# A change to a kernel

A Trainium2 kernel in raw Bass. Each change is traced through the code before it is run; then its result is given, and at the end why.

## The inputs

From the reference program:

~~~python
D_MODEL = 1024
BATCH = 1
SEQ = 512
DEPTH = 1
ATTN_HEAD_DIM = 64
ATTN_WIDTH = D_MODEL // 2
ATTN_HEADS = ATTN_WIDTH // ATTN_HEAD_DIM
GLA_HEADS = 4
GLA_VAL_WIDTH = D_MODEL // 2
GLA_KEY_WIDTH = GLA_VAL_WIDTH // 2
GLA_DK = GLA_KEY_WIDTH // GLA_HEADS
GLA_DV = GLA_VAL_WIDTH // GLA_HEADS
GLA_GATE_RANK = 16
GLA_TAU = 16.0
GLA_CHUNK = 64
MIX_WIDTH = ATTN_WIDTH + GLA_VAL_WIDTH
IN_SPLITS = (ATTN_WIDTH, ATTN_WIDTH, ATTN_WIDTH,
             GLA_KEY_WIDTH, GLA_KEY_WIDTH, GLA_VAL_WIDTH, GLA_VAL_WIDTH, 2 * GLA_GATE_RANK)
IN_WIDTH = sum(IN_SPLITS)
DILATED_BRANCHES = ((128, 1), (512, 4), (2048, 16))
HALF_SPAN = 64
T5_BUCKETS = 32
T5_MAX_DISTANCE = 1024
NEG_INF = -1e30
N_EXPERTS = 32
TOP_K = 4
D_FF = D_MODEL
SWIGLU_LIMIT = 7.0
SWIGLU_ALPHA = 1.702
MOE_BLOCK = 128
NORM_EPS = 1e-5
kernel_name = "hybrid_dilated_attn_gla_moe_encoder"
_drawn_inputs = setup_inputs
def setup_inputs(seed: int = 0) -> dict:
    key = jax.random.key(seed)
    ks = jax.random.split(key, 20)
    f32 = jnp.float32
    nrm = lambda k, shape, s: jax.random.normal(k, shape, f32) * s
    return {
        "x": nrm(ks[0], (BATCH, SEQ, D_MODEL), 1.0),
        "norm1_g": 1.0 + nrm(ks[1], (DEPTH, D_MODEL), 0.02),
        "w_in": nrm(ks[2], (DEPTH, D_MODEL, IN_WIDTH), D_MODEL ** -0.5),
        "rel_bias": nrm(ks[3], (T5_BUCKETS, ATTN_HEADS), 0.5),
        "gla_wg_fwd": nrm(ks[4], (DEPTH, GLA_GATE_RANK, GLA_KEY_WIDTH), GLA_GATE_RANK ** -0.5),
        "gla_bg_fwd": nrm(ks[5], (DEPTH, GLA_KEY_WIDTH), 0.1),
        "gla_wg_bwd": nrm(ks[6], (DEPTH, GLA_GATE_RANK, GLA_KEY_WIDTH), GLA_GATE_RANK ** -0.5),
        "gla_bg_bwd": nrm(ks[7], (DEPTH, GLA_KEY_WIDTH), 0.1),
        "gla_norm_g": 1.0 + nrm(ks[8], (DEPTH, GLA_VAL_WIDTH), 0.02),
        "w_out": nrm(ks[9], (DEPTH, MIX_WIDTH, D_MODEL), MIX_WIDTH ** -0.5),
        "norm2_g": 1.0 + nrm(ks[10], (DEPTH, D_MODEL), 0.02),
        "router_w": nrm(ks[11], (DEPTH, D_MODEL, N_EXPERTS), D_MODEL ** -0.5),
        "router_b": nrm(ks[12], (DEPTH, N_EXPERTS), 0.01),
        "moe_w1": nrm(ks[13], (DEPTH, N_EXPERTS, D_MODEL, 2 * D_FF), D_MODEL ** -0.5),
        "moe_b1": nrm(ks[14], (DEPTH, N_EXPERTS, 2 * D_FF), 0.01),
        "moe_w2": nrm(ks[15], (DEPTH, N_EXPERTS, D_FF, D_MODEL), D_FF ** -0.5),
        "moe_b2": nrm(ks[16], (DEPTH, N_EXPERTS, D_MODEL), 0.01),
        "final_g": 1.0 + nrm(ks[17], (D_MODEL,), 0.02),
    }
def setup_inputs(seed=0):
    import zlib
    import numpy as np
    out = dict(_drawn_inputs(seed))
    spreads = {}
    factors = {'moe_b1': 8.0, 'moe_b2': 8.0, 'final_g': 2.874}
    for name, (base, spread) in spreads.items():
        noise = np.random.default_rng([zlib.crc32(name.encode()), seed]).standard_normal(out[name].shape)
        drawn = base * np.exp(spread * noise) if base else spread * noise
        out[name] = __import__('jax').numpy.asarray(drawn.astype(out[name].dtype))
    for name, factor in factors.items():
        out[name] = (out[name] * factor).astype(out[name].dtype)
    return out
~~~

## The kernel

This version passes the check below. Parts that the changes do not touch are left out, as marked.

~~~python
from contextlib import ExitStack
import numpy as np
import concourse.bass as bass
from concourse import mybir
F32 = mybir.dt.float32
I32 = mybir.dt.int32
U32 = mybir.dt.uint32
ALU = mybir.AluOpType
ACT = mybir.ActivationFunctionType
AX = mybir.AxisListType
P = 128
D, SEQ = 1024, 512
NT, NK = SEQ // P, D // P
# ... lines 14 to 22 left out
E, TOPK, FF = 32, 4, 1024
NF = FF // P
LIMIT, ALPHA = 7.0, 1.702
SLOTS = 96
GR = 32
NG = SLOTS // GR
NJ = P // GR
# ... lines 30 to 32 left out
OV_COLS = E * THR
COLS = E + OV_COLS + 1
PAD = 4096
NEG = -1e30
REL = 1024
TW = SEQ + 3 * P
CI, CU, CO, CIO = 0, 128, 256, 384
# ... lines 40 to 46 stand in the diff
    i = np.arange(SLOTS)
    return GR * (i // GR) + 8 * (i % 4) + i % GR // 4
def shape_constants():
    cf, cl = np.zeros((P, NCF), np.float32), np.zeros((P, NG * P), np.float32)
    p = np.arange(P)
    cf[:, CI:CI + P] = np.eye(P)
    cf[:, CU:CU + P] = np.triu(np.ones((P, P)), 1)
    cf[:, CO:CO + P] = 1.0
    cf[:, CIO:CTH] = np.arange(E)
# ... lines 56 to 61 stand in the diff
    s, c = np.arange(P)[:, None], np.arange(P)[None, :]
    same = s // CH == c // CH
    ci = np.zeros((P, 2 * P), np.int32)
    ci[:, 0:P] = same & (s <= c)
    ci[:, P:2 * P] = same & (s >= c)
    rel = (SEQ - 1) - np.arange(REL)
# ... lines 68 to 124 left out
def encoder_block(nc, x, norm1_g, norm2_g, bg_f, bg_b, gla_g, w_in, rel_bias, wg_f, wg_b, w_out, router_w, router_b,
                  w1, b1, w2, b2, final_g, const_f, const_late, const_i, const_rel, out):
    ctx = ExitStack()
    def sem(name):
        return ctx.enter_context(nc.semaphore(name))
    SIZE = 53208
    RING = 40960
    mem = ctx.enter_context(nc.sbuf_tensor("mem", [P, SIZE], F32))
    def view(at, *shape, parts=P, dt=F32):
        n = int(np.prod(shape))
        assert at + n <= SIZE
        a = mem[0:parts, at:at + n]
        if dt is not F32:
            a = a.bitcast(dt)
        if len(shape) == 2:
            a = a.rearrange("p (a b) -> p a b", a=shape[0])
        if len(shape) == 3:
            a = a.rearrange("p (a b c) -> p a b c", a=shape[0], b=shape[1])
        if len(shape) == 4:
            a = a.rearrange("p (a b c d) -> p a b c d", a=shape[0], b=shape[1], c=shape[2])
        return a
    W1 = [view(16384 * q, NK, 2 * FF) for q in range(2)]
    W2 = view(32768, NF, D)
# ... lines 148 to 164 left out
    ST = view(o_ga, 4, NCH, DV)
# ... lines 166 to 172 left out
    def take(n):
        nonlocal at
        at += n
        return at - n
# ... lines 177 to 184 left out
    MSUM = [view(take(E), E) for _ in range(2)]
    JUNK2 = view(take(512), 512)
    FST, RK = view(take(TOPK), TOPK), view(take(1), 1)
    assert at <= o_ks, at
    X = view(RING, NT, D)
    o_l = RING
# ... lines 191 to 197 stand in the diff
    JUNK = view(o_t, D)
    ABS = [view(o_t + 512 * q, 2, 2, P) for q in range(2)]
    HN = [view(o_t + D * q, D) for q in range(2)]
    HT = [view(o_t + 2048 + NK * P * q, NK, P) for q in range(2)]
    XG = view(o_t, NG, D // NJ)
    XT = view(o_t + 768, NG, NK, GR)
    at = o_t + 4096
    OH0 = [view(at + 2 * COLS * (t % NG) + 2 * E + SLOTS * (t // NG), SLOTS) for t in range(NT)]
    SEL = [view(at + 2 * COLS * g + 2 * E + 2 * SLOTS, P) for g in range(NG)]
    TAB = view(at, NG, COLS, 2)
    TABI = view(take(2 * NG * COLS), NG, COLS, 2, dt=I32)
    T96 = view(take(2 * E), 2 * E, parts=SLOTS)
    CMP = view(take(E * THR), E, THR)
    NB, BE = view(take(E), E), view(take(E), E)
    PAIR = view(take(HALF), HALF, parts=GR)
# ... lines 213 to 225 stand in the diff
    AV = view(o_av, NT, 512)
    MSK = view(o_av, 2, 512)
    o_wg, o_zt, o_gz = take(512), take(512), take(256)
    WGt, ZT = view(o_wg, 2, 256), view(o_zt, SEQ)
    win["gz"] = view(o_gz, NK, 32)
# ... lines 231 to 237 stand in the diff
    VT = view(take(NV), NV)
    EG = view(take(32), 4, NCH)
    ssq = view(take(NT * 2), NT, 2)
    st4 = view(take(NT), NT)
    st16 = view(take(16), NT, HG)
    mx4, den4, rden = (view(take(16), 4, NT) for _ in range(3))
# ... lines 244 to 247 left out
    g4 = view(take(NT), NT)
    RA = view(take(NT * TOPK), NT * TOPK)
# ... lines 250 to 257 stand in the diff
    o_pay = take(NT * TOPK * 2)
    PAY, PAYI = view(o_pay, NT, TOPK, 2), view(o_pay, NT, TOPK, 2, dt=I32)
    DST = view(take(NT * TOPK), NT * TOPK, dt=I32)
    OVC = view(take(TOPK * THR), TOPK, THR)
    OV, SA, NO = (view(take(TOPK), TOPK) for _ in range(3))
    EMAP = view(take(64), 64, parts=1, dt=I32)
    CMAP = view(take(64), 64, parts=1, dt=I32)
    PAIRS = view(take(3), 3, parts=1, dt=I32)
    assert at <= o_ci + 2 * P, at
# ... lines 267 to 280 stand in the diff
    tab_d = nc.dram_tensor("tab_d", [SLOTS * OV_COLS, 2], I32)
    jobs = pre_jobs()
    index = {name: j for j, (name, _, _) in enumerate(jobs)}
    emptied, before = [], []
    count, last = {"v": 0, "a": 0}, {}
    for j, (_, e, b) in enumerate(jobs):
# ... lines 287 to 292 left out
    def bank_of(name):
        return bank[jobs[index[name]][2]]
# ... lines 295 to 309 left out
    s_ms = sem("pool_memset")
    ch_v, ch_a = sem("vector_chain"), sem("scalar_chain")
    s_var, s_sq, s_sd = sem("variance_ready"), sem("squares_summed"), sem("root_taken")
# ... lines 313 to 326 left out
    s_tabr, s_acc0 = sem("table_ready"), sem("residual_stored")
    s_emap, s_cmap, s_pay = sem("block_count_ready"), sem("block_maps_ready"), sem("overflow_entries_ready")
    s_tz, s_ov, s_ovl = sem("overflow_table_zero"), sem("overflow_stored"), sem("overflow_loaded")
# ... lines 330 to 335 stand in the diff
    s_oh0, s_g2q = sem("first_onehot_ready"), sem("norm2_quarters_loaded")
    s_b1, s_b1p = sem("b1_loaded"), sem("b1_spread")
    s_hf, s_sig, s_act = sem("hidden_full"), sem("sigmoid_ready"), sem("act_ready")
    s_gi, s_gc, s_si = sem("glu_input_ready"), sem("gates_copied"), sem("rows_ready")
    s_at, s_yf, s_yn = sem("act_t_ready"), sem("y_full"), sem("y_ready")
    s_b2, s_b2p, s_yb = sem("b2_loaded"), sem("b2_spread"), sem("y_with_b2_ready")
    s_yl = [sem(f"sum{t}_loaded") for t in range(NT)]
    s_fin, s_out, s_fg, s_sum = sem("final_ready"), sem("out_stored"), sem("final_g_loaded"), sem("final_root_inverted")
    s_row, s_vl, s_ohl = sem("token_row_loaded"), sem("last_tokens_copied"), sem("last_onehot_ready")
# ... lines 345 to 351 stand in the diff
        return engine.value_load(PAIRS[0:1, n:n + 1], min_val=(2, E // 2 - 1, E // 2 - 3)[n], max_val=E // 2 + HALF)
    block = ctx.enter_context(nc.Block())
    @block.sync
    def _(sp):
# ... lines 356 to 364 left out
        sp.dma_start(CF[:, P:NCF], const_f[:, P:NCF]).then_inc(s_const, 16)
# ... lines 366 to 374 left out
        sp.dma_start(G2, bass.AP(norm2_g.tensor, 0, [[0, P], [1, D]])).then_inc(s_rw, 16)
        sp.dma_start(RB, bass.AP(router_b.tensor, 0, [[0, P], [1, E]])).then_inc(s_rw, 16)
# ... lines 377 to 380 left out
        def static_w2(f, e):
            sp.dma_start(W2[:, 4 * f:4 * f + 4, :],
                         w2[e].rearrange("(p f) n -> p f n", f=NF)[:, 4 * f:4 * f + 4, :]).then_inc(s_w2[f], 16)
# ... lines 384 to 389 left out
        for j in range(NJ):
            sp.dma_start(G2Q[GR * j:GR * (j + 1), :], bass.AP(norm2_g.tensor, j * (D // NJ), [[0, GR], [1, D // NJ]])).then_inc(s_g2q, 16)
        for g in range(NG):
# ... lines 393 to 399 stand in the diff
            quarter = slice(512 * t, 512 * (t + 1))
            sp.dma_start(W1[1][:, NK - 2:NK, quarter],
# ... lines 402 to 404 left out
            sp.wait_ge(s_hn, t + 1)
            sp.dma_start(hn_d[t * P:(t + 1) * P, :], HN[t % 2]).then_inc(s_hst[t], 16)
# ... lines 407 to 412 stand in the diff
        def load_w1(q, k, e):
            sp.dma_start(W1[q][:, 2 * k:2 * k + 2, :],
                         w1[bass.ds(e, 1), :, :].rearrange("e (p k) n -> (e p) k n", k=NK)[:, 2 * k:2 * k + 2, :]
                         ).then_inc(s_w1[q][k], 16)
        def load_w2(f, e):
            sp.dma_start(W2[:, 4 * f:4 * f + 4, :],
                         w2[bass.ds(e, 1), :, :].rearrange("e (p f) n -> (e p) f n", f=NF)[:, 4 * f:4 * f + 4, :]
                         ).then_inc(s_w2[f], 16)
        def reload(i, q, place):
            e1 = sp.value_load(EMAP[0:1, bass.ds(2 * i + (q + 1), 1)], min_val=0, max_val=E - 1)
            e2 = sp.value_load(EMAP[0:1, bass.ds(2 * i + (q + 2), 1)], min_val=0, max_val=E - 1)
            for k in range(NK // 2 + 1):
                if k == place:
                    for f in range(2):
                        sp.wait_ge(s_used, 2 * USES * i + (USES * q + NK // 2 + f + 1))
                        load_w2(f, e1)
                if k < NK // 2:
                    if k < place:
                        sp.wait_ge(s_used, 2 * USES * i + (USES * q + k + 1))
                    load_w1(q, k, e2)
        early = loaded(sp, N_EARLY)
        with sp.Fori(0, early) as i:
            for q in range(2):
                reload(i, q, NK // 2)
            sp.wait_ge(s_cmap, 2)
# ... lines 438 to 440 left out
        sp.wait_ge(s_used, 2 * USES * pairs + NK // 2)
        sp.dma_start(ROW, bass.AP(const_rel.tensor, 33 * REL, [[0, P], [1, SEQ]])).then_inc(s_row, 16)
        sp.dma_start(FG, bass.AP(final_g.tensor, 0, [[0, P], [1, D]])).then_inc(s_fg, 16)
        e1 = sp.value_load(EMAP[0:1, bass.ds(2 * pairs + 1, 1)], min_val=0, max_val=E - 1)
# ... lines 445 to 451 stand in the diff
            sp.wait_ge(s_fin, t + 1)
            sp.dma_start(out[t * P:(t + 1) * P, :], XF[:, t, :]).then_inc(s_out, 16)
        sp.wait_ge(s_out, 16 * NT)
    @block.tensor
    def _(pe):
# ... lines 457 to 462 left out
        def full(name, ins):
            assert index[name] == done[0], (name, jobs[done[0]])
            done[0] += 1
            ins.then_inc(bank_full, 1)
# ... lines 467 to 594 left out
        def gla_out(t):
# ... lines 596 to 603 left out
            parts = [(d, half) for d in range(2) for half in range(2)
# ... lines 605 to 731 left out
            full(("x0", r // 2), first_tokens(u, r))
        b = begin(("rep",))
# ... lines 734 to 740 stand in the diff
            for j in range(NJ):
# ... lines 742 to 754 stand in the diff
        def expert(i, q, groups):
            pe.wait_ge(s_xt, 2 * NG * i + (NG * q + NG))
            for k in range(NK - LATE):
                if k % 2 == 0:
                    pe.wait_ge(s_w1[q][k // 2], 16 * i + 16)
                for r in range(groups):
                    m = hidden(q, r, k)
                if k % 2:
                    m.then_inc(s_used, 1)
            pe.wait_ge(s_w1[q][NK // 2 - 1], 16 * i + (16 + 16 * (NT - 1) * q))
            for r in range(groups):
                for k in range(NK - LATE, NK):
                    m = hidden(q, r, k)
                    if r == groups - 1 and k % 2 and (groups == NG or k < NK - 1):
                        m.then_inc(s_used, 1)
                if r < NG - 1:
# ... lines 771 to 791 stand in the diff
        with pe.Fori(0, full_pairs) as i:
            expert(i, 0, NG)
            expert(i, 1, NG)
        with pe.Fori(full_pairs, pairs + 1) as i:
# ... lines 796 to 819 stand in the diff
        pool.memset(held, 0.0).then_inc(s_ms, 1)
        pool.memset(EPSt, EPS).then_inc(s_ms, 1)
        pool.memset(DUM, 1.0).then_inc(s_ms, 1)
        pool.memset(RX, 1.0).then_inc(s_ms, 1)
        pool.memset(WGt, 0.0).then_inc(s_ms, 1)
        pool.wait_ge(s_ms, 5)
# ... lines 826 to 829 left out
        pool.memset(MSK, 1.0).then_inc(s_ms, 1)
        pool.wait_ge(s_ms, 6)
        pool.memset(MSK[:, 0, bass.ds(0, NCH, CH)], 0.0).then_inc(s_ms, 1)
        pool.memset(MSK[:, 1, bass.ds(CH - 1, NCH, CH)], 0.0).then_inc(s_ms, 1)
        pool.wait_ge(s_b, 4)
        pool.memset(AB, 0.0).then_inc(s_zero, 1)
        def hold(n):
# ... lines 837 to 843 stand in the diff
        def directions_added(t):
            wait_empty(pool, ("at", t, 0), ("at", t, 1))
            if t >= 2:
                wait_full(pool, ("o", t - 2, 1))
            both = slice(2 * (t % 2), 2 * (t % 2) + 2)
            pool.tensor_tensor(ABS[t % 2].rearrange("p q f c -> p (q f) c"),
                               AB_PARTS[:, both, :, 0, :].rearrange("p q f c -> p (q f) c"),
                               AB_PARTS[:, both, :, 1, :].rearrange("p q f c -> p (q f) c"), ALU.add).then_inc(s_abs, 1)
# ... lines 852 to 864 stand in the diff
                pool.indirect_dma_start(out=XG[:, r, :], out_offset=None, in_=quarters,
                                        in_offset=bass.IndirectOffsetOnAxis(GI[:, r:r + 1], 0),
                                        bounds_check=last_row, oob_is_err=False).then_inc(s_gath, 16)
        def normed(t):
            for n in range(2):
                half = slice(n * 512, (n + 1) * 512)
                wait_empty(pool, ("wo", t, n))
                pool.tensor_tensor(HN[t % 2][:, half], X[:, t, half], G2[:, half], ALU.mult).then_inc(s_hx, 1)
        def overflow(t):
            pool.wait_ge(s_pay, t + 1)
            hold(NG + 1 + t)
            for a in range(TOPK):
                pool.indirect_dma_start(out=tab_d.ap(), out_offset=bass.IndirectOffsetOnAxis(DST[:, TOPK * t + a:TOPK * t + a + 1], 0),
                                        in_=PAYI[:, t, a, :], in_offset=None, bounds_check=last_entry,
                                        oob_is_err=False).then_inc(s_ov, 16)
# ... lines 880 to 889 left out
        pool.memset(TABI[:, :, COLS - 1, :], 0).then_inc(s_idx, 1)
        pool.wait_ge(s_hst[2], 16)
# ... lines 892 to 930 stand in the diff
            ins.then_inc(bank_empty["a"], 1)
        def plain(name, dst, scale=1.0):
            wait_full(act, name)
            emptied_by(act.activation(dst, bank_of(name)[:, :], ACT.Copy, scale=scale))
        def by_tiles(name, k, scale=1.0):
            wait_full(act, name)
            emptied_by(act.activation(MIX[:, k // 4, :, k % 4, :], bank_of(name)[:, :].rearrange("p (t b) -> p t b", t=NT), ACT.Copy,
                                      scale=scale))
        def mean_root(t, done):
            act.wait_ge(s_sq, done)
            act.activation(st4[:, t:t + 1], st4[:, t:t + 1], ACT.Sqrt, bias=EPSt, scale=1.0 / D).then_inc(s_sd, 1)
# ... lines 942 to 944 left out
        act.dma_start(ident, const_f[:, 0:P]).then_inc(s_ident, 16)
        for src, at_row in ((norm1_g, V1), (norm2_g, V2), (bg_f, VB), (bg_b, VB + 2), (gla_g, VG)):
            act.dma_start(VRW[at_row:at_row + src.shape[0], :], src).then_inc(s_vec, 16)
        act.wait_ge(s_ms, 3)
        act.activation(DUM[:, 0:1], DUM[:, 1:2], ACT.Sqrt)
        for t in range(NT):
            act.wait_ge(s_x[t], 16)
            act.activation(JUNK, X[:, t, :], ACT.Square, accum_out=st4[:, t:t + 1]).then_inc(s_sq, 1)
            mean_root(t, t + 1)
        for t in range(1, NT):
            wait_empty(act, ("vec",))
            wait_full(act, ("nT", t, 1))
            for c in range(4):
                k = 4 + c
                ins = act.activation(NTt[:, k, t * P:(t + 1) * P], bank_of(("nT", t, 1))[:, c * P:(c + 1) * P], ACT.Copy,
                                     scale=VT[:, V1 + k:V1 + k + 1])
# ... lines 961 to 970 left out
        def bias_rows(h):
            act.dma_start(TB[:, h % 4, :], bass.AP(rel_d, h * REL, [[1, P], [1, TW]])).then_inc(s_tb[h % 4], 16)
        act.wait_ge(s_sq, NT)
# ... lines 974 to 978 left out
        for i in range(4):
# ... lines 980 to 982 left out
            act.activation(gT_[:, i, :], gT_[:, i, :], ACT.Exp, scale=-1.0).then_inc(ch_a, 1)
# ... lines 984 to 986 left out
        def decays(i):
# ... lines 988 to 990 left out
            act.activation(KS[:, i, :], KS[:, i, :], ACT.Exp, scale=1.0 / TAU).then_inc(s_ex, 1)
            act.activation(KD[:, i, :], gB[:, i, :], ACT.Exp, scale=-1.0 / TAU).then_inc(s_ex, 1)
            act.activation(QD[:, i, :], gB[:, i, :], ACT.Exp, scale=1.0 / TAU).then_inc(s_ex, 1)
            act.activation(EG[:, i, :], gB[:, i, bass.ds(first, NCH, CH)], ACT.Exp, scale=1.0 / TAU).then_inc(s_ex, 1)
# ... lines 995 to 1002 left out
        def probs(i, t):
            act.wait_ge(s_neg, NT * i + t + 1)
            for h in (2 * i, 2 * i + 1):
                act.activation(LP[h][:, t, :], LP[h][:, t, :], ACT.Exp, bias=mx4[:, h % 4, t:t + 1],
                               accum_out=den4[:, h % 4, t:t + 1]).then_inc(s_p, 1)
# ... lines 1008 to 1034 left out
        for t in range(NT):
            wait_full(act, ("go", t))
            act.activation(GO[:, t, :], bank_of(("go", t))[:, :], ACT.Sigmoid).then_inc(s_sig0, 1)
# ... lines 1038 to 1053 left out
        def squares(t, n):
            wait_empty(act, ("wo", t, n))
            act.wait_ge(s_sq, NT + 2 * t + n)
            act.activation(JUNK2, X[:, t, n * 512:(n + 1) * 512], ACT.Square,
                           accum_out=ssq[:, t, n:n + 1]).then_inc(s_sq, 1)
# ... lines 1059 to 1062 left out
        def top_exp(t):
            act.wait_ge(s_exg, t + 1)
            act.activation(GT[:, t, :], GT[:, t, :], ACT.Exp, accum_out=g4[:, t:t + 1]).then_inc(s_exr, 1)
        for t in range(NT):
# ... lines 1067 to 1078 left out
            act.activation(HN[t % 2], HN[t % 2], ACT.Copy, scale=st4[:, t:t + 1]).then_inc(s_hn, 1)
# ... lines 1080 to 1083 left out
        act.wait_ge(s_cmap, 2)
        pairs = loaded(act, N_PAIRS)
        with act.Fori(0, 2 * pairs + 2) as g:
# ... lines 1087 to 1104 stand in the diff
            act.activation(JUNKF, XF[:, t, :], ACT.Square, accum_out=st4[:, t:t + 1]).then_inc(s_sq, 1)
            mean_root(t, NT + 2 * NT + t + 1)
    @block.vector
    def _(v):
        chain = [0]
        def link(ins):
            chain[0] += 1
            ins.then_inc(ch_v, 1)
            v.wait_ge(ch_v, chain[0])
        def emptied_by(ins):
            ins.then_inc(bank_empty["v"], 1)
# ... lines 1116 to 1119 left out
        def normalized(t):
            v.wait_ge(s_sd, t + 1)
            link(v.reciprocal(st4[:, t:t + 1], st4[:, t:t + 1]))
            v.tensor_scalar(XN[:, t, :], X[:, t, :], st4[:, t:t + 1], None, ALU.mult).then_inc(s_xn, 1)
# ... lines 1124 to 1156 left out
        def decayed(i):
            for dst, src, n in ((KS, GK, 1), (KD, GK, 2), (QD, GQ, 3)):
                v.wait_ge(s_ex, 4 * i + n)
                v.tensor_tensor(dst[:, i, :], dst[:, i, :], src[:, i % 2, :], ALU.mult).then_inc(s_k, 1)
        v.wait_ge(s_ms, 8)
# ... lines 1162 to 1190 left out
        def states(i):
# ... lines 1192 to 1196 left out
            for q, n in enumerate(order):
                add = bank_of(("ds", i, n % 2))[:, (n // 2) * DV:(n // 2 + 1) * DV]
                to = n - 1 if back else n + 1
                if q == 0:
                    ins = v.tensor_copy(ST[:, i, to, :], add)
                else:
                    ins = v.scalar_tensor_tensor(ST[:, i, to, :], ST[:, i, n, :], EG[:, i, n:n + 1], add,
# ... lines 1204 to 1234 left out
        mask = CIt[:, 0:2 * P].rearrange("p (d c) -> p d c", d=2)
        def masked(t):
            for par in range(2):
# ... lines 1238 to 1240 left out
                for fc in range(2):
                    ins = v.copy_predicated(
# ... lines 1243 to 1333 left out
        def overflowing(t):
# ... lines 1335 to 1337 left out
            v.tensor_copy(PAYI[:, t, :, 0], CF[:, CTK + t:CTK + t + 1].to_broadcast([P, TOPK])).then_inc(ch_v, 1)
# ... lines 1339 to 1364 left out
        v.tensor_scalar(MANY, bank_of(("total",))[0:GR, 4:E], float(2 * GR), None, ALU.is_gt).then_inc(ch_v, 1)
# ... lines 1366 to 1370 left out
        def linked(*some):
            for ins in some:
                ins.then_inc(ch_v, 1)
# ... lines 1374 to 1395 left out
        v.tensor_scalar(PAIRS[:, N_EARLY:N_EARLY + 1], FULL[0:1, :], float(rest), PNL[0:1, 0:1],
                        ALU.is_equal, ALU.add).then_inc(s_emap, 1)
        v.tensor_scalar(PAIRS[:, N_PAIRS:N_PAIRS + 1], FULL[0:1, :], float(rest), PNE[0:1, 0:1],
                        ALU.is_equal, ALU.add).then_inc(s_emap, 1)
# ... lines 1400 to 1403 left out
        emptied_by(v.tensor_tensor(XG[:, 0:2, :], bank_of(("x0", 0))[:, :].rearrange("p (r n) -> p r n", r=2),
                                   G2Q.unsqueeze(1).to_broadcast([P, 2, D // NJ]), ALU.mult))
        wait_full(v, ("x0", 1))
        emptied_by(v.tensor_tensor(XG[:, 2, :], bank_of(("x0", 1))[:, 0:D // NJ], G2Q, ALU.mult))
        wait_empty(v, ("x0", 1))
        tokens_turned()
# ... lines 1410 to 1416 stand in the diff
               v.tensor_scalar(SHIFT, FULL, 2.0, float(1 - 2 * rest), ALU.mult, ALU.add),
               v.scalar_tensor_tensor(DIF, NTH, -1.0, FEW, ALU.add, ALU.subtract),
               v.tensor_tensor(OVE, wide(BE[0:GR, :], E), BLK.unsqueeze(2).to_broadcast([GR, 2, E]), ALU.is_le))
# ... lines 1420 to 1442 left out
        linked(v.tensor_tensor(OM, OM, UNKNOWN, ALU.mult),
               v.tensor_tensor(COLS_IN[:, 0:2, 0], REST, OF, ALU.add))
        linked(v.tensor_tensor(COLS_IN[:, 2:4, 0], REST, OM, ALU.add))
        linked(v.transpose(ROWS_OUT.rearrange("p a b -> p (a b)"), COLS_IN.rearrange("p a b -> p (a b)")))
        lines = ROWS_OUT[0:1, :, :].rearrange("p (m a) b -> p m (a b)", m=2)
        v.tensor_copy(EMAP[:, 4:64], lines[:, 0, 4:64]).then_inc(s_cmap, 1)
        v.tensor_copy(CMAP[:, 4:64], lines[:, 1, 4:64]).then_inc(s_cmap, 1)
        def next_b1():
# ... lines 1451 to 1458 stand in the diff
        before_loop = chain[0]
        with v.Fori(0, 2 * pairs + 2) as g:
            steps = [0]
            def step(ins):
                steps[0] += 1
                ins.then_inc(ch_v, 1)
                v.wait_ge(ch_v, STEPS * g + before_loop + steps[0])
            v.wait_ge(s_b1p, g + 1)
            def clamp(r):
                if r < NG - 1:
                    v.wait_ge(s_hf, 2 * g + r + 1)
                else:
                    v.wait_ge(s_used, USES * g + NK // 2)
# ... lines 1472 to 1478 left out
            def swiglu(r):
# ... lines 1480 to 1482 left out
                v.transpose(ATT[:, r, :, :], ACTV[:, r, :].rearrange("p (i f) -> p f i", f=NF)).then_inc(s_at, 1)
            for r in range(NG):
                clamp(r)
                swiglu(r)
            v.wait_ge(s_b1, 16 * g + 32)
# ... lines 1488 to 1527 stand in the diff
        total(2)
        total(3)
# ... lines 1530 to 1532 left out
def kernel(**inputs):
    import concourse.bacc as bacc
    from concourse.bass_utils import run_bass_kernel_spmd
    cf, cl, ci, oh = shape_constants()
# ... lines 1537 to 1554 left out
~~~

## The check

Each version is built for the chip and then run in the instruction-level simulator with its race detector on. The run must end, and the outputs must be finite and agree with the reference within bounds. A version can fail by a data race, a semaphore race, a deadlock, NaN or inf, wrong values, a read of memory that it has not written, or a refusal by the build. The simulator fills memory that was never written with NaN and refuses most reads of bytes that still belong to an earlier tile. The race detector takes semaphore waits and drains, with what follows from them, as order. Queue order serves between TensorE's matmuls and transposes, except in the row-tile case below; on another engine it does not order a compute instruction's write after an earlier compute instruction's read, whatever the distance. It also counts as data races, when nothing orders them, two engines on one PSUM bank and 32-partition quadrant, reads included; two matmuls from different row tiles of one tiling mode into one bank and quadrant; and two Pool instructions in which different Q7 cores both read or both write the same 16 partitions, the cores being counted from each operand's start partition. A wait on an engine's compute instruction covers its earlier compute instructions. Most reads of SBUF or PSUM bytes last written under another tensor's name are refused, padding included.

## Change 1, to the kernel above

~~~diff
--- before.py
+++ after.py
@@ -40,7 +40,8 @@
 CTH = CIO + E
 CTK = CTH + THR
 CJ = CTK + NT
-CSN = CJ + 1
+CJP = CJ + 1
+CSN = CJP + 1
 NCF = CSN + SLOTS
 V1, V2, VB, VG, NV = 0, 8, 16, 20, 24
 def ranks_of_slots():
@@ -56,6 +57,7 @@
     cf[:, CTH:CTK] = SLOTS * np.arange(1, THR + 1)
     cf[:, CTK:CJ] = NJ * (P * np.arange(NT)[None, :] + p[:, None] - PAD)
     cf[:, CJ] = NJ * PAD + p // GR
+    cf[:, CJP] = 2 * PAD + p // (2 * GR)
     cf[:, CSN:NCF] = ranks_of_slots() + 1
     for g in range(NG):
         cl[:, g * P:(g + 1) * P] = p[:, None] == GR * g + p[None, :] % GR
@@ -191,7 +193,7 @@
     HB = view(o_l, NG, 2 * FF // NJ)
     SGM = view(o_l + 1536, NG, FF // NJ)
     ACTV = view(o_l + 2304, NG, FF // NJ)
-    YB = view(o_l + 2304, NG, D // NJ)
+    YB, YB3 = view(o_l + 2304, D // 2), view(o_l + 2304 + D // 2, D // NJ)
     ATT = view(o_l + 3072, NG, NF, GR)
     o_t = RING + 4096
     TB = view(o_t, 4, TW)
@@ -213,13 +215,15 @@
     BLK = view(take(2), 2, parts=GR)
     PN, PN2, PNE, PNL, FULL, FULL2, FIRST, SHIFT = (view(take(1), 1, parts=GR) for _ in range(8))
     REST, OF, OM, OU, UNKNOWN, USED = (view(take(2), 2, parts=GR) for _ in range(6))
-    YN = view(o_t + 2048, NG, D // NJ)
-    z = o_t + 2816
+    YN, YN3 = view(o_t + 2048, D // 2), view(o_t + 2048 + D // 2, D // NJ)
+    TABP, TABPI = view(o_t + 2816, COLS, 2), view(o_t + 2816, COLS, 2, dt=I32)
+    B2T, B2T3 = view(o_t + 1536, D // 2), view(o_t + 3202, D // NJ)
+    B2Q = view(o_t + 3584, D // 2)
+    z = o_t + 3202
     MANY, NTH, FEW, DIF, ORD = (view(z + E * n, E - 4, parts=GR) for n in range(5))
     WHO = view(z + 160, 2, E - 4, parts=GR)
     OVE = view(z + 224, 2, E, parts=GR)
-    COLS_IN, ROWS_OUT = view(z + 288, 4, GR, parts=GR), view(z + 416, 4, GR, parts=GR)
-    assert z + 544 <= o_t + 4 * TW
+    assert z + 288 <= o_t + 3584
     assert at <= o_t + 4 * TW + 2048, at
     at = o_t + 4 * TW + 2048
     o_av = o_t + 4 * TW
@@ -231,7 +235,8 @@
     SQT = view(o_zt, SEQ)
     G2Q = view(o_zt, D // NJ)
     B1Q, B1T = view(o_wg, 2 * FF // NJ), view(o_zt, 2 * FF // NJ)
-    B2Q, B2T = view(o_gz, D // NJ), view(o_t + 1536, D // NJ)
+    COLS_IN, ROWS_OUT = view(o_zt + 256, 4, GR, parts=GR), view(o_zt + 384, 4, GR, parts=GR)
+    B2Q3 = view(o_gz, D // NJ)
     CF = view(take(NCF), NCF)
     o_ci = take(2 * P)
     CIt = view(o_ci, 2 * P, dt=I32)
@@ -250,8 +255,8 @@
     CJI = view(take(1), 1, dt=I32)
     RB = view(take(E), E)
     held = view(take(3 + NG + NT), 3 + NG + NT)
-    GI, SI = (view(take(NG), NG, dt=I32) for _ in range(2))
-    GTC, VL = view(take(NG), NG), view(take(NG), NG)
+    GI, SI = view(take(NG), NG, dt=I32), view(take(2), 2, dt=I32)
+    GTC, VL = view(take(2), 2), view(take(1), 1)
     EPSt, DUM = view(take(1), 1), view(take(4), 4)
     assert at <= SIZE, at
     at = o_ci
@@ -267,14 +272,14 @@
     XF = view(0, NT, D)
     FG = view(4096, D)
     JUNKF = view(5120, D)
-    OHL, ROW = view(6144, NG, SEQ), view(6144 + NG * SEQ, SEQ)
+    OHL, ROW = view(6144, SEQ), view(6144 + SEQ, SEQ)
     ident = CF[:, CI:CI + P]
     ones = CF[:, CO:CO + P]
     above = CF[:, CU:CU + P]
     thr = CF[:, CTH:CTH + THR].unsqueeze(1)
     banks = ctx.enter_context(nc.psum_tensor("banks", [P, 8 * 512], F32))
     bank = [banks[:, 512 * i:512 * (i + 1)] for i in range(8)]
-    WIDE = banks[:, 1024:3072].rearrange("p (j n) -> p j n", j=NJ)[:, :, 0:D // NJ]
+    LAST = [banks[:, 512 * b:512 * b + D] for b in (0, 6, 4, 2)]
     rel_d = nc.dram_tensor("rel_d", [HA, REL], F32)
     hn_d = nc.dram_tensor("hn_d", [SEQ, D], F32)
     sum_d = nc.dram_tensor("sum_d", [SEQ * NJ, D // NJ], F32)
@@ -330,6 +335,7 @@
     s_w1 = [[sem(f"w1_{'ab'[q]}{k}_loaded") for k in range(NK // 2)] for q in range(2)]
     s_w2 = [sem(f"w2_half{f}_loaded") for f in range(2)]
     s_used = sem("weight_slot_used")
+    s_pad = sem("last_column_cleared")
     s_idx, s_gath, s_yst = sem("indices_copied"), sem("tokens_gathered"), sem("y_added")
     s_xt = sem("xt_ready")
     s_sel = sem("spread_loaded")
@@ -345,7 +351,6 @@
     s_add, s_tot = sem("last_block_turned"), sem("total_ready")
     USES = NK // 2 + 2
     LATE = 3
-    LAST = ((2, 3, 4, 5), (6, 7, 0, 1), (6, 7, 0, 1), (2, 3, 4, 5))
     STEPS = 9
     N_FULL, N_PAIRS, N_EARLY = 0, 1, 2
     def loaded(engine, n):
@@ -393,7 +398,7 @@
             sp.dma_start(SEL[g], const_late[:, g * P:(g + 1) * P]).then_inc(s_sel, 16)
         sp.wait_ge(s_tz, 16)
         sp.dma_start(B1Q[::GR, :], b1[0, :].rearrange("(j n) -> j n", j=NJ)).then_inc(s_b1, 16)
-        sp.dma_start(B2Q[::GR, :], b2[0, :].rearrange("(j n) -> j n", j=NJ)).then_inc(s_b2, 16)
+        sp.dma_start(B2Q3[::GR, :], b2[0, :].rearrange("(j n) -> j n", j=NJ)).then_inc(s_b2, 16)
         rows = sum_d.ap().rearrange("(t p j) n -> t p (j n)", p=P, j=NJ)
         for t in range(NT):
             wait_full(sp, ("wo", t, 1))
@@ -407,6 +412,8 @@
             sp.dma_start(rows[t], X[:, t, :]).then_inc(s_acc0, 16)
         static_w2(1, 0)
         wait_full(sp, ("tab",))
+        for h in range(2):
+            sp.dma_start(B2Q[2 * GR * h:2 * GR * (h + 1):GR, :], bass.AP(b2.tensor, h * (D // 2), [[0, 2], [1, D // 2]])).then_inc(s_b2, 16)
         static_w1(1, 2, 1)
         sp.wait_ge(s_emap, 3)
         pairs = loaded(sp, N_PAIRS)
@@ -445,7 +452,7 @@
         for f in range(2):
             sp.wait_ge(s_used, 2 * USES * pairs + (NK // 2 + f + 1))
             load_w2(f, e1)
-        sp.wait_ge(s_yst, 96 * pairs + 48)
+        sp.wait_ge(s_yst, 64 * pairs + 32)
         for t in range(NT):
             sp.dma_start(XF[:, t, :], rows[t]).then_inc(s_yl[t], 16)
         for t in range(NT):
@@ -734,7 +741,10 @@
         wait_empty(pe, ("tab",))
         pe.wait_ge(s_sel, 16 * NG)
         for g in range(NG):
-            m = pe.matmul(b[:, g * 2 * E:(g + 1) * 2 * E], SEL[g][0:SLOTS, :], T96, start=True, stop=True)
+            pe.matmul(b[:, g * 2 * E:(g + 1) * 2 * E], SEL[g][0:SLOTS, :], T96, start=True, stop=True)
+        for h in range(2):
+            m = pe.matmul(b[2 * GR * h:2 * GR * (h + 1), NG * 2 * E:(NG + 1) * 2 * E], ident[0:SLOTS, 0:2 * GR], T96,
+                          start=True, stop=True)
         full(("rep",), m)
         assert done[0] == len(jobs)
         def hidden(q, r, k):
@@ -742,13 +752,18 @@
                 m = pe.matmul(bank[r][GR * j:GR * (j + 1), :], XT[:, r, k, :],
                               W1[q][:, k, 512 * j:512 * (j + 1)], start=k == 0, stop=k == NK - 1)
             return m
-        def product(r, f2):
-            for c in range(2):
+        def pair_product(half):
+            for f in range(4 * half, 4 * half + 4):
+                for c in range(NJ):
+                    h, r = c // 2, c % 2
+                    m = pe.matmul(bank[3][GR * c:GR * (c + 1), :], ATT[:, r, f, :], W2[:, f, 512 * h:512 * (h + 1)],
+                                  start=f == 0, stop=f == NF - 1, skip_group_check=True)
+            return m
+        def third_product(half):
+            for f in range(4 * half, 4 * half + 4):
                 for j in range(NJ):
-                    m = pe.matmul(bank[3 + r][GR * j:GR * (j + 1), 0:256],
-                                  ATT[:, r, 2 * f2 + c, :], W2[:, 2 * f2 + c, 256 * j:256 * (j + 1)],
-                                  start=f2 == 0 and c == 0, stop=f2 == NF // 2 - 1 and c == 1,
-                                  skip_group_check=True)
+                    m = pe.matmul(bank[4][GR * j:GR * (j + 1), 0:256], ATT[:, 2, f, :], W2[:, f, 256 * j:256 * (j + 1)],
+                                  start=f == 0, stop=f == NF - 1, skip_group_check=True)
             return m
         def also():
             return pe.matmul(bank[7][:, 0:4], ident, ident[:, 0:4], start=True, stop=True, skip_group_check=True)
@@ -771,21 +786,20 @@
                     m.then_inc(s_hf, 1)
             if groups < NG:
                 also().then_inc(s_used, 1)
-            for r, f in (((0, 0), (1, 0), (0, 1), (2, 0), (1, 1), (2, 1)) if groups == NG else
-                         ((0, 0), (1, 0), (0, 1), (1, 1))):
-                if f == 0:
-                    pe.wait_ge(s_at, 2 * NG * i + (NG * q + r + 1))
-                if r == 0:
-                    pe.wait_ge(s_w2[f], 32 * i + (16 * q + 16))
-                product(r, 2 * f)
-                m = product(r, 2 * f + 1)
-                if f == 1 and r < NG - 1:
+            pe.wait_ge(s_at, 2 * NG * i + (NG * q + 2))
+            for half in range(2):
+                pe.wait_ge(s_w2[half], 32 * i + (16 * q + 16))
+                m = pair_product(half)
+                if half:
                     m.then_inc(s_yf, 1)
-                elif r == groups - 1:
+                elif groups < NG:
                     m.then_inc(s_used, 1)
-            if groups < NG:
-                also().then_inc(s_used, 1)
-                pe.wait_ge(s_at, 2 * NG * i + (NG * q + NG))
+                if half == 0 or groups < NG:
+                    pe.wait_ge(s_at, 2 * NG * i + (NG * q + NG))
+                if groups == NG:
+                    third_product(half).then_inc(s_used, 1)
+                elif half:
+                    also().then_inc(s_used, 1)
         pe.wait_ge(s_emap, 3)
         full_pairs = loaded(pe, N_FULL)
         pairs = loaded(pe, N_PAIRS)
@@ -796,24 +810,18 @@
             expert(i, 0, NG)
             expert(i, 1, NG - 1)
         pe.wait_ge(s_yl[0], 16)
-        for j in range(NJ):
-            if j:
-                pe.wait_ge(s_yb, 2 * NG * pairs + (NG + j))
-            pe.matmul(bank[LAST[0][j]][:, 0:D // NJ], ident, XF[:, 0, j * (D // NJ):(j + 1) * (D // NJ)],
-                      start=True, stop=False, skip_group_check=True)
-        pe.wait_ge(s_ohl, NG - 1)
+        for h in range(2):
+            half = slice(512 * h, 512 * (h + 1))
+            pe.matmul(LAST[0][:, half], ident, XF[:, 0, half], start=True, stop=False, skip_group_check=True)
+        pe.wait_ge(s_ohl, 1)
+        pe.wait_ge(s_yn, 4 * pairs + 3)
         for t in range(NT):
             if t == 2:
-                pe.wait_ge(s_tot, 1)
-            if t == 3:
-                pe.wait_ge(s_fin, 1)
-            for r in range(NG - 1):
-                if t == 0:
-                    pe.wait_ge(s_yn, 2 * NG * pairs + (NG + r + 1))
-                for j in range(NJ):
-                    m = pe.matmul(bank[LAST[t][j]][:, 0:D // NJ], OHL[GR * j:GR * (j + 1), r, t * P:(t + 1) * P],
-                                  YN[GR * j:GR * (j + 1), r, :], start=t > 0 and r == 0, stop=r == NG - 2,
-                                  skip_group_check=True)
+                pe.wait_ge(s_yb, 4 * pairs + 4)
+            for h in range(2):
+                r = slice(2 * GR * h, 2 * GR * (h + 1))
+                m = pe.matmul(LAST[t][:, 512 * h:512 * (h + 1)], OHL[r, t * P:(t + 1) * P], YN[r, :], start=t > 0, stop=True,
+                              skip_group_check=True)
             m.then_inc(s_add, 1)
     @block.gpsimd
     def _(pool):
@@ -837,7 +845,7 @@
             pool.tensor_tensor(held[:, 2 + n:3 + n], held[:, 0:1], held[:, 1:2], ALU.add)
         wait_full(pool, ("gate", 3))
         pool.memset(B1Q, 0.0).then_inc(s_ms, 1)
-        pool.memset(B2Q, 0.0).then_inc(s_ms, 1)
+        pool.memset(B2Q3, 0.0).then_inc(s_ms, 1)
         pool.wait_ge(s_ms, 10)
         pool.dma_start(tab_d.ap().rearrange("(s c) v -> s (c v)", s=SLOTS), B1Q[0:SLOTS, 0:2 * OV_COLS].bitcast(I32)).then_inc(s_tz, 16)
         pool.wait_ge(s_tz, 16)
@@ -852,13 +860,12 @@
         for t in range(NT):
             directions_added(t)
         last_row = pool.to_reg(SEQ * NJ - 1)
+        last_half = pool.to_reg(SEQ * 2 - 1)
         last_entry = pool.to_reg(SLOTS * OV_COLS - 1)
         quarters = hn_d.ap().rearrange("t (j n) -> (t j) n", j=NJ)
-        def rows_of(dst, column):
-            return pool.tensor_tensor(dst, TABI[:, :, column, 0:1].rearrange("p a b c -> p (a b c)"),
-                                      CJI.to_broadcast([P, NG]), ALU.add)
         def gather(column, copied):
-            rows_of(GI, column).then_inc(s_idx, 1)
+            pool.tensor_tensor(GI, TABI[:, :, column, 0:1].rearrange("p a b c -> p (a b c)"),
+                               CJI.to_broadcast([P, NG]), ALU.add).then_inc(s_idx, 1)
             pool.wait_ge(s_idx, copied)
             hold(NG)
             for r in range(NG):
@@ -892,39 +899,56 @@
         pool.wait_ge(s_hst[3], 16)
         pool.wait_ge(s_tabr, 1)
         pool.wait_ge(s_xt, NG)
+        pool.memset(TABPI[:, COLS - 1, :], 0).then_inc(s_pad, 1)
         gather(slice(1, 2), 2)
         overflow(3)
         pool.wait_ge(s_ov, 16 * NT * TOPK)
         for j in range(NJ):
             pool.dma_start(TABI[GR * j:GR * (j + 1), :, E:COLS - 1, :],
                            tab_d.ap().rearrange("(g i c) v -> i g c v", g=NG, i=GR)).then_inc(s_ovl, 16)
-        pool.wait_ge(s_ovl, 16 * NJ)
+        for h in range(2):
+            pool.dma_start(TABPI[2 * GR * h:2 * GR * (h + 1), E:COLS - 1, :],
+                           tab_d.ap().rearrange("(s c) v -> s c v", s=SLOTS)[0:2 * GR]).then_inc(s_ovl, 16)
+        pool.wait_ge(s_ovl, 16 * (NJ + 2))
+        pool.wait_ge(s_pad, 1)
+        pool.wait_ge(s_tabr, 3)
         pool.wait_ge(s_cmap, 2)
         pool.wait_ge(s_acc0, 16 * NT)
         pool.wait_ge(s_emap, 3)
         pairs = loaded(pool, N_PAIRS)
+        def gates(column):
+            pool.tensor_copy(GTC[:, 0:1], TABP[:, bass.ds(column, 1), 1:2].rearrange("p b c -> p (b c)")).then_inc(s_gc, 1)
+            pool.tensor_copy(GTC[:, 1:2], TAB[:, 2, bass.ds(column, 1), 1:2].rearrange("p b c -> p (b c)")).then_inc(s_gc, 1)
         with pool.Fori(0, 2 * pairs + 1) as g:
             column = pool.value_load(CMAP[0:1, bass.ds(g, 1)], min_val=0, max_val=COLS - 1)
-            pool.tensor_copy(GTC, TAB[:, :, bass.ds(column, 1), 1:2].rearrange("p a b c -> p (a b c)")).then_inc(s_gc, 1)
-            rows_of(SI, bass.ds(column, 1)).then_inc(s_si, 1)
+            gates(column)
+            pool.tensor_copy(VL, TABPI[:, bass.ds(column, 1), 0:1].rearrange("p b c -> p (b c)")).then_inc(s_vl, 1)
+            pool.tensor_tensor(SI[:, 1:2], TABI[:, 2, bass.ds(column, 1), 0:1].rearrange("p b c -> p (b c)"), CJI, ALU.add).then_inc(s_si, 1)
             column = pool.value_load(CMAP[0:1, bass.ds(g + 2, 1)], min_val=0, max_val=COLS - 1)
             pool.wait_ge(s_xt, NG * g + 2 * NG)
             gather(bass.ds(column, 1), g + 3)
-            pool.wait_ge(s_si, g + 1)
-            for r in range(NG):
-                pool.wait_ge(s_yn, NG * g + r + 1)
-                hold(r)
-                pool.indirect_dma_start(out=sum_d.ap(), out_offset=bass.IndirectOffsetOnAxis(SI[:, r:r + 1], 0),
-                                        in_=YN[:, r, :], in_offset=None, bounds_check=last_row, oob_is_err=False,
-                                        compute_op=ALU.add).then_inc(s_yst, 16)
-            pool.wait_ge(s_yst, 48 * g + 48)
+            pool.wait_ge(s_vl, g + 1)
+            hold(2)
+            pool.tensor_scalar(SI[:, 0:1], VL, 0.5, CF[:, CJP:CJP + 1], ALU.mult, ALU.add).then_inc(s_si, 1)
+            pool.wait_ge(s_si, 2 * g + 2)
+            pool.wait_ge(s_yn, 2 * g + 1)
+            hold(0)
+            pool.indirect_dma_start(out=sum_d.ap().rearrange("(t h) n -> t (h n)", h=2), out_offset=bass.IndirectOffsetOnAxis(SI[:, 0:1], 0),
+                                    in_=YN, in_offset=None, bounds_check=last_half, oob_is_err=False,
+                                    compute_op=ALU.add).then_inc(s_yst, 16)
+            pool.wait_ge(s_yn, 2 * g + 2)
+            hold(1)
+            pool.indirect_dma_start(out=sum_d.ap(), out_offset=bass.IndirectOffsetOnAxis(SI[:, 1:2], 0),
+                                    in_=YN3, in_offset=None, bounds_check=last_row, oob_is_err=False,
+                                    compute_op=ALU.add).then_inc(s_yst, 16)
+            pool.wait_ge(s_yst, 32 * g + 32)
         column = pool.value_load(CMAP[0:1, bass.ds(2 * pairs + 1, 1)], min_val=0, max_val=COLS - 1)
-        pool.tensor_copy(GTC, TAB[:, :, bass.ds(column, 1), 1:2].rearrange("p a b c -> p (a b c)")).then_inc(s_gc, 1)
-        pool.tensor_copy(VL, TABI[:, :, bass.ds(column, 1), 0:1].rearrange("p a b c -> p (a b c)")).then_inc(s_vl, 1)
+        gates(column)
+        pool.tensor_copy(VL, TABPI[:, bass.ds(column, 1), 0:1].rearrange("p b c -> p (b c)")).then_inc(s_vl, 1)
         pool.wait_ge(s_row, 16)
-        pool.wait_ge(s_vl, 1)
-        for r in range(NG - 1):
-            pool.tensor_scalar(OHL[:, r, :], ROW, VL[:, r:r + 1], None, ALU.is_equal).then_inc(s_ohl, 1)
+        pool.wait_ge(s_vl, 2 * pairs + 2)
+        hold(2)
+        pool.tensor_scalar(OHL, ROW, VL, None, ALU.is_equal).then_inc(s_ohl, 1)
     @block.scalar
     def _(act):
         def emptied_by(ins):
@@ -1087,18 +1111,22 @@
             following = act.value_load(EMAP[0:1, bass.ds(g + 1, 1)], min_val=0, max_val=E - 1)
             act.wait_ge(s_b1p, g + 1)
             act.dma_start(B1Q[::GR, :], b1[bass.ds(following, 1), :].rearrange("e (j n) -> (e j) n", j=NJ)).then_inc(s_b1, 16)
-            act.wait_ge(s_b2p, g + 1)
-            act.dma_start(B2Q[::GR, :], b2[bass.ds(following, 1), :].rearrange("e (j n) -> (e j) n", j=NJ)).then_inc(s_b2, 16)
+            act.wait_ge(s_b2p, 2 * g + 2)
+            act.dma_start(B2Q3[::GR, :], b2[bass.ds(following, 1), :].rearrange("e (j n) -> (e j) n", j=NJ)).then_inc(s_b2, 16)
+            for h in range(2):
+                act.dma_start(B2Q[2 * GR * h:2 * GR * (h + 1):GR, :],
+                              b2[bass.ds(following, 1), 512 * h:512 * (h + 1)].to_broadcast([2, D // 2])).then_inc(s_b2, 16)
             for r in range(NG):
                 act.wait_ge(s_gi, NG * g + r + 1)
                 act.activation(SGM[:, r, :], HB[:, r, 0:512:2], ACT.Sigmoid, scale=ALPHA).then_inc(s_sig, 1)
-            act.wait_ge(s_gc, g + 1)
-            for r in range(NG):
-                act.wait_ge(s_yb, NG * g + r + 1)
-                act.activation(YN[:, r, :], YB[:, r, :], ACT.Copy, scale=GTC[:, r:r + 1]).then_inc(s_yn, 1)
+            act.wait_ge(s_gc, 2 * g + 2)
+            act.wait_ge(s_yb, 2 * g + 1)
+            act.activation(YN, YB, ACT.Copy, scale=GTC[:, 0:1]).then_inc(s_yn, 1)
+            act.wait_ge(s_yb, 2 * g + 2)
+            act.activation(YN3, YB3, ACT.Copy, scale=GTC[:, 1:2]).then_inc(s_yn, 1)
         act.activation(DUM[:, 2:3], DUM[:, 1:2], ACT.Sqrt)
         act.wait_ge(s_add, 1)
-        act.activation(JUNKF.rearrange("p (j n) -> p j n", j=NJ), WIDE, ACT.Square, accum_out=st4[:, 0:1]).then_inc(s_sq, 1)
+        act.activation(JUNKF, LAST[0], ACT.Square, accum_out=st4[:, 0:1]).then_inc(s_sq, 1)
         mean_root(0, NT + 2 * NT + 1)
         for t in range(1, NT):
             act.wait_ge(s_tot, t)
@@ -1410,7 +1438,10 @@
         wait_full(v, ("rep",))
         rows = bank_of(("rep",))[:, 0:NG * 2 * E].rearrange("p (g e v) -> p g e v", g=NG, v=2)
         v.tensor_copy(TABI[:, :, 0:E, 0], rows[:, :, :, 0]).then_inc(s_tabr, 1)
-        emptied_by(v.tensor_copy(TAB[:, :, 0:E, 1], rows[:, :, :, 1]))
+        v.tensor_copy(TAB[:, 2, 0:E, 1], rows[:, 2, :, 1]).then_inc(s_tabr, 1)
+        both = bank_of(("rep",))[:, NG * 2 * E:(NG + 1) * 2 * E].rearrange("p (e v) -> p e v", v=2)
+        v.tensor_copy(TABPI[:, 0:E, 0], both[:, :, 0]).then_inc(s_tabr, 1)
+        emptied_by(v.tensor_copy(TABP[:, 0:E, 1], both[:, :, 1]))
         overflowing(u)
         linked(v.tensor_scalar(FULL2, FULL, 2.0, None, ALU.mult),
                v.tensor_scalar(FIRST, FULL, float(rest), None, ALU.add),
@@ -1451,8 +1482,11 @@
             v.stream_shuffle(B1T, B1Q, [0] * GR).then_inc(s_b1p, 1)
         v.wait_ge(s_b1, 16)
         next_b1()
-        v.wait_ge(s_b2, 16)
-        v.stream_shuffle(B2T, B2Q, [0] * GR).then_inc(s_b2p, 1)
+        def next_b2():
+            v.stream_shuffle(B2T, B2Q, [0] * GR).then_inc(s_b2p, 1)
+            v.stream_shuffle(B2T3, B2Q3, [0] * GR).then_inc(s_b2p, 1)
+        v.wait_ge(s_b2, 48)
+        next_b2()
         v.wait_ge(s_acc0, 16 * NT)
         v.wait_ge(s_cmap, 2)
         pairs = loaded(v, N_PAIRS)
@@ -1488,40 +1522,26 @@
             v.wait_ge(s_gath, 16 * NG * g + 16 * NG)
             tokens_turned()
             next_b1()
-            v.wait_ge(s_b2, 16 * g + 32)
-            for r in range(NG):
-                if r < 2:
-                    v.wait_ge(s_yf, 2 * g + r + 1)
-                else:
-                    v.wait_ge(s_used, USES * g + USES)
-                    v.wait_ge(s_at, NG * g + NG)
-                v.tensor_tensor(YB[:, r, :], bank[3 + r][:, 0:256], B2T,
-                                ALU.add).then_inc(s_yb, 1)
-            v.wait_ge(s_yb, NG * g + NG)
+            v.wait_ge(s_b2, 48 * g + 96)
+            v.wait_ge(s_yf, g + 1)
+            v.tensor_tensor(YB, bank[3][:, :], B2T, ALU.add).then_inc(s_yb, 1)
+            v.wait_ge(s_used, USES * g + USES)
+            v.tensor_tensor(YB3, bank[4][:, 0:256], B2T3, ALU.add).then_inc(s_yb, 1)
+            v.wait_ge(s_yb, 2 * g + 2)
             v.tensor_copy(DUM[:, 0:1], DUM[:, 1:2])
-            v.stream_shuffle(B2T, B2Q, [0] * GR).then_inc(s_b2p, 1)
+            next_b2()
             assert steps[0] == STEPS
         def final_norm(t):
             st = st4[:, t:t + 1]
             v.wait_ge(s_sd, 2 * NT + 2 + t)
             v.reciprocal(st, st).then_inc(s_sum, 1)
             v.wait_ge(s_sum, t + 1)
-            if t == 0:
-                quarters = [a.rearrange("p (j n) -> p j n", j=NJ) for a in (XF[:, t, :], FG)]
-                v.scalar_tensor_tensor(quarters[0], WIDE, st, quarters[1], ALU.mult, ALU.mult).then_inc(s_fin, 1)
-            else:
-                v.scalar_tensor_tensor(XF[:, t, :], XF[:, t, :], st, FG, ALU.mult, ALU.mult).then_inc(s_fin, 1)
+            whole = LAST[0] if t == 0 else XF[:, t, :]
+            v.scalar_tensor_tensor(XF[:, t, :], whole, st, FG, ALU.mult, ALU.mult).then_inc(s_fin, 1)
         def total(t):
             v.wait_ge(s_yl[t], 16)
             v.wait_ge(s_add, t + 1)
-            if t == NT - 1:
-                whole = XF[:, t, :].rearrange("p (j n) -> p j n", j=NJ)
-                ins = v.tensor_tensor(whole, whole, WIDE, ALU.add)
-            else:
-                for j in range(NJ):
-                    part = XF[:, t, j * (D // NJ):(j + 1) * (D // NJ)]
-                    ins = v.tensor_tensor(part, part, bank[LAST[t][j]][:, 0:D // NJ], ALU.add)
-            ins.then_inc(s_tot, 1)
+            v.tensor_tensor(XF[:, t, :], XF[:, t, :], LAST[t], ALU.add).then_inc(s_tot, 1)
         v.wait_ge(s_fg, 16)
         total(1)
         final_norm(0)
~~~

### Trace

1. The diff in order.
- Constants: `CJP` column added to `CF`, value `2 * PAD + p // (2 * GR)`; `NCF` grows by 1.
- `YB`/`YB3` replace the three-group `YB`.
- `YN`/`YN3`, `TABP`/`TABPI`, `B2T`/`B2T3` and `B2Q` placed in the `o_t` area; `z` moved to `o_t + 3202`.
- `COLS_IN`, `ROWS_OUT` moved to `o_zt + 256` and `o_zt + 384`; `B2Q3` at `o_gz`.
- `SI`, `GTC`, `VL` resized; `OHL` becomes one row set; `LAST` becomes bank pairs 0, 6, 4, 2.
- Semaphore `s_pad` added; SP's b2 loads and `s_yst` total changed.
- PE: two more `rep` matmuls, `pair_product` into bank 3, `third_product` into bank 4, new final sums.
- Pool: pair table load, gates, half-row scatter, single one-hot.
- ACT: three b2 loads per trip, two `YN` scalings, `LAST[0]` square.
- Vector: table copies, `next_b2`, `YB` adds, final norm and totals.

2. Slot mapping. `c = 0..3` gives h = 0,0,1,1 and r = 0,1,0,1, so partition 64h + 32r + i of bank 3 holds slot 32r + i, half h. The pair table uses `ident[0:SLOTS, 0:2 * GR]` at partitions 64h, giving slot p % 64. The table load takes rows `[0:2 * GR]` at 64h. These agree.

3. Scatter index. `CTK` holds 4·(token − 4096); times 0.5 plus 8192 + h gives 2·token + h, the row of the `"(t h) n -> t (h n)"` view with 512 columns. An entry of 0 gives 8192 + h, above 1023, and is skipped. The third group still uses 4·token + j. Correct.

4. Layout of `o_t`. `z - (o_t + 2816)` = 386 = 2·193, which fits COLS = 32 + 32·5 + 1 if THR is 5 (its line is left out). `XG` ends at 768, `XT` at 1536, `B2T` at 2048, `YN` at 2560, `YN3` at 2816, `TABP` at 3202, `B2T3` at 3458, `B2Q` runs 3584 to 4096. Scratch runs 3202 to 3490. `B2T3` overlaps scratch, but its shuffle follows the scratch reads, and `linked(v.transpose(...))` comes between; that helper's final lines are left out, though its name and use put a wait there. In `CF`, one column is added while `SI`, `GTC` and `VL` shrink by 1, 1 and 2, so space shrinks.

5. Is unfilled `B2Q` read? Only partitions 0, 32, 64, 96 get b2. The others hold `HT[1]` bytes, columns 3584 to 4096 of the same tensor `mem`, on all 128 partitions. They are written, and the shuffle takes row 0 of each group of 32. SP loads after `wait_full(sp, ("tab",))`, past the router products. Closed.

6. Expert counts. Full expert: `s_used` gets 2 in k = 0..4, then k = 5 and 7, then two `third_product` increments: 6 = USES. Short expert: k = 1, 3, 5, `also`, `pair_product(0)`, `also`: 6. `s_yf` is 1 each, matching `g + 1`. The W2 half f release at 4 + f + 1 follows its last reader in both cases.

7. Does `YB` overwrite `ACTV` before its transposes have read it? Vector waits `s_yf` g + 1; PE raised it in half 1, after `pe.wait_ge(s_at, ... + NG)` in half 0. All three transposes are done. `YB3` waits later still. The removed `s_at` wait is thus covered.

8. Bank reuse. Next `pair_product` needs `s_at` of expert g + 1, which follows both `YB` adds of g. At the end, banks 0 and 1 were last read by clamps before `s_at` NG; banks 6 and 7 have no engine reader there; banks 4, 5 wait `s_yb` 4·pairs + 4; bank 3 is covered by `s_yn` 4·pairs + 3, and bank 2 by `s_at`. The K = 64 row tiles at 0 and 64 write different banks. Short experts leave bank 4 with finite data of the expert before, whose index is expected to be skipped.

9. b2 loop. `s_b2` starts at 48, adds 48 per trip: vector waits 96 at g = 0, 144 at g = 1, 48g + 96 at the last. ACT waits `s_b2p` 2g + 2, the two shuffles of the previous round. `B2T` is rewritten only after `s_yb` 2g + 2.

10. Pool. `s_vl` g + 1, `s_si` 2g + 2, `s_yn` 2g + 1 and 2g + 2, `s_yst` 32g + 32 match the increments; SP's 64·pairs + 32 is 2·pairs + 1 trips. After the loop, `VL` number 2·pairs + 2. `VL` is rewritten after the scalar op was waited through `s_si`. `YN` is rewritten by ACT only after `s_gc` of the next trip, which follows the `s_yst` wait.

11. Moved `COLS_IN`, `ROWS_OUT`. `ROWS_OUT` is `view(o_zt + 384, 4, GR, parts=GR)`: columns 384 to 511 of `o_zt`, partitions 0 to 31. `B1T` is `view(o_zt, 2 * FF // NJ)`: columns 0 to 511, 128 partitions. `G2Q` uses only 0 to 255 and does not meet them. `B1T` does. Which instruction last reads `ROWS_OUT`, and what orders the first `B1T` write after it?

12. The Vector lines are:
- `linked(v.transpose(ROWS_OUT..., COLS_IN...))`
- `v.tensor_copy(EMAP[:, 4:64], lines[:, 0, 4:64]).then_inc(s_cmap, 1)`
- `v.tensor_copy(CMAP[:, 4:64], lines[:, 1, 4:64]).then_inc(s_cmap, 1)`
- `v.wait_ge(s_b1, 16)`
- `next_b1()`, that is `v.stream_shuffle(B1T, B1Q, [0] * GR)`.

`lines` is partition 0 of `ROWS_OUT`: the copies read `o_zt` columns 388 to 447 and 452 to 511. The shuffle writes all of these.

13. Could the wait between close it? `s_b1` 16 is raised by SP's first `B1Q` load, issued after `sp.wait_ge(s_tz, 16)`, a Pool DMA of the table zeroing. Neither depends on the two copies. The `linked` wait covers the transpose, which precedes them. `v.wait_ge(s_cmap, 2)` does stand in the code, but after `next_b1()`, `next_b2()` and `s_acc0`. No line is hidden between the copies and the shuffle: the definition of `next_b1` is followed directly by its body. The check gives Vector queue order no force for a write after an earlier read. The Trainium skill's Vector engine page likewise says that its DRAIN is not a data-visibility fence. In the old layout `ROWS_OUT` lay in the `o_t` scratch, clear of `B1T`. The pair is unordered on every schedule.

14. Remaining: `LAST[t]` adds span two banks with one PSUM input each, and `st` and `FG` are in SBUF; legal as seen. The `rep` matmuls write columns 0 to 255 of one bank with K = 96 from partition 0 and never accumulate; the half outputs start at partitions 0 and 64. Closed.

15. Arithmetic and counts hold. The one certain fault is the write of `B1T` over `ROWS_OUT` while the `EMAP` and `CMAP` copies are not waited for, met before the expert loop. No build refusal or earlier fault appears in the printed lines. Forecast: the race detector reports a data race in SBUF between the `EMAP`/`CMAP` copies and the first `B1T` shuffle.

Verdict before the run: it fails with a data race (chance of passing: 5 in 100).

### Result

The version failed with a data race.

~~~text
RaceCondition: Single-core race (core 0)
WRITE(mem) without proper synchronization with prior op READ(mem) which is DVE instruction #437, but this WRITE is only synchronized with DVE instructions through #436.
Prior Instruction I-3954 : DVE TensorCopy wait:S[vector_chain]>=168 out=[dt.int32@mem_set+52575:[[53208, 1], [1, 60]]] in=[dt.float32@mem_set+51588:[[53208, 1], [1, 60]]]  update:S[block_maps_ready]++1
Current Instruction I-3957 : DVE StreamShuffle wait:S[b1_loaded]>=16 out=[dt.float32@mem_set+51200:[[53208, 128], [1, 512]]] in=[dt.float32@mem_set+50688:[[53208, 128], [1, 512]]] mask=(0, 0, 0, 0, 0, 0, 0, 0, 0, 0, 0, 0, 0, 0, 0, 0, 0, 0, 0, 0, 0, 0, 0, 0, 0, 0, 0, 0, 0, 0, 0, 0)  update:S[b1_spread]++1
~~~

## Trying a fix

Step 13 found this fault. The `EMAP` copy, DVE instruction #437, reads `ROWS_OUT` from column 51588 = 51200 + 388; the `B1T` shuffle writes 51200 to 51711, ordered only through #436. Waiting for `s_cmap` 2 before `next_b1()` also covers the `CMAP` copy.

~~~diff
--- before.py
+++ after.py
@@ -1482,4 +1482,5 @@
             v.stream_shuffle(B1T, B1Q, [0] * GR).then_inc(s_b1p, 1)
         v.wait_ge(s_b1, 16)
+        v.wait_ge(s_cmap, 2)
         next_b1()
         def next_b2():
~~~

Both copies raise `s_cmap` and stand earlier in Vector's own order, so the wait ends and orders the shuffle after both reads. It covers earlier scratch reads too, which serves the `B2T3` shuffle. No count or space total changes. The remaining risk is a second fault that the stop hid, in the table loads, the half-row scatter or the final banks; the trace found none there. Chance of passing: 77 in 100.

The patched version passed the check.

The run confirms that waiting for `s_cmap` 2 before `next_b1()` clears the reported race and that no other fault stopped the check; the patched version was not run on a chip. The patch cures the missing order. It gives up only an overlap of the first `B1T` shuffle with the two copies, and leaves the later `v.wait_ge(s_cmap, 2)` on Vector redundant. The printed code shows no further place to mend.

## Why change 1 failed

The deciding rule is the check's: on Vector, queue order does not order a write after an earlier read, so a semaphore wait or a drain must cover the read. Before the change `ROWS_OUT` lay at `z + 416` with `z = o_t + 2816`, clear of `B1T`, and the shuffle needed no such wait. For a chip, the Trainium skill's Vector engine page measures stale reads after writes on one engine; this case is a write after a read, so harm there is unclear.

The trace in hindsight. The forecast before the first run was right. Step 11 decided it by asking what orders the first `B1T` write after the last `ROWS_OUT` read, and steps 12 and 13 found the copies and no wait; these deciding steps hold. Step 13 leans partly on the warning that the DRAIN is not a data-visibility fence. That warning concerns a read after a write, so the check's own rule carries the case. Step 4 assumed that THR is 5, and a wait in `linked`, whose final lines are left out. The message supports the latter: Vector was synchronised through #436 and the copy waits on `vector_chain`. The pass of the patched version answers the remaining doubts in the simulator only.

To carry over. When a scratch view is moved onto another buffer's columns, find its last reader and check that a semaphore wait or a drain covering that read stands before the first write of the other buffer, even when both run on the Vector engine.
